# A change to a kernel

A Trainium2 kernel in Tile. Each change is traced through the code before it is run; then its result is given, and at the end why.

## The inputs

From the reference program:

~~~python
D_MODEL = 1024
BATCH = 1
SEQ = 512
DEPTH = 2
CHUNK = 64
Q_BLOCK = 128
D_MIX = D_MODEL
N_GROUPS = 4
GROUP_WIDTH = D_MIX // N_GROUPS
HEAD_DIM = 64
GROUP_HEADS = GROUP_WIDTH // HEAD_DIM
MLA_Q_LORA = D_MODEL // 4
MLA_KV_LORA = D_MODEL // 8
MLA_NOPE = HEAD_DIM
MLA_ROPE = HEAD_DIM // 2
MLA_V = HEAD_DIM
ROPE_BASE = 10000.0
DIFF_QK = HEAD_DIM // 2
IDX_HEADS = 8
IDX_DIM = 32
TOPK_MAX = 256
CONV_WIDTH = 3
NUM_BUCKETS = 32
MAX_DISTANCE = 128
N_BIAS_HEADS = 2 * GROUP_HEADS + GROUP_HEADS
NORM_EPS = 1e-6
NEG = -1e30
IN_COLS = sum(w for _, w in IN_SPLITS)
DEPTH_2 = 1
MIX_WIDTH = D_MODEL
N_HEADS = MIX_WIDTH // HEAD_DIM
N_HEADS_B = N_HEADS // 4
N_HEADS_A = N_HEADS - N_HEADS_B
WIDTH_A = N_HEADS_A * HEAD_DIM
WIDTH_B = N_HEADS_B * HEAD_DIM
DILATED_PATTERNS = ((128, 1), (512, 4), (2048, 16))
DIL_BLOCK = 128
MOBA_BLOCK = 256
MOBA_TOPK = 3
MOBA_QCHUNK = 64
N_MEM = 256
CROSS_HEADS = 4
CROSS_HEAD_DIM = D_MODEL // CROSS_HEADS
REL_BUCKETS = 32
def setup_inputs(seed=0):
    out = dict(first_inputs(seed))
    for name, value in second_inputs(seed + 1).items():
        if name != "x":
            out[name + "_2"] = value
    return out
def setup_inputs(seed=0):
    import zlib
    import numpy as np
    out = dict(_drawn_inputs(seed))
    spreads = {}
    factors = {'mla_qa_g': 8.0,
     'mla_kva_g': 7.48,
     'g_out_b_2': 3.321,
     'g_cross_2': 8.0,
     'g_mem_2': 8.0,
     'g_ffn2_2': 3.751}
    for name, (base, spread) in spreads.items():
        noise = np.random.default_rng([zlib.crc32(name.encode()), seed]).standard_normal(out[name].shape)
        drawn = base * np.exp(spread * noise) if base else spread * noise
        out[name] = __import__('jax').numpy.asarray(drawn.astype(out[name].dtype))
    for name, factor in factors.items():
        out[name] = (out[name] * factor).astype(out[name].dtype)
    return out
~~~

## The kernel

This version passes the check below. Parts that the changes do not touch are left out, as marked.

~~~python
import math
from contextlib import ExitStack
import numpy as np
import concourse.bass as bass
import concourse.tile as tile
from concourse import mybir
F32 = mybir.dt.float32
F32R = mybir.dt.float32r
I32 = mybir.dt.int32
AF = mybir.ActivationFunctionType
OP = mybir.AluOpType
AX = mybir.AxisListType
PSUM = bass.MemoryType.PSUM
DRAM = bass.MemoryType.DRAM
P = 128
S = 512
D = 1024
KT = 8
DEPTH = 2
DFF = 2816
FT = DFF // P
NMEM = 256
EPS = 1e-6
NEG = -1e30
WCH = 1024
UPITCH = 640
UCOPY = 37
_GC = {}
# ... lines 29 to 34 left out
NG = _n
YORDER = (2, 3, 0, 1, 6, 7, 4, 5)
class Net:
    def __init__(self, tc, es, A, out):
        self.tc, self.nc, self.A, self.out = tc, tc.nc, A, out
        nc = self.nc
        pool = lambda **k: es.enter_context(tc.tile_pool(**k))
# ... lines 42 to 47 left out
        self.pj = pool(name="pj", bufs=3, space=PSUM)
        self.sc = pool(name="sc", bufs=2, space=PSUM)
        self.pt = pool(name="pt", bufs=2, space=PSUM)
        self.pv = pool(name="pv", bufs=1, space=PSUM)
        self.dr = pool(name="dr", bufs=1, space=DRAM)
        self.nw, self.wmod = 0, 0
        self.banks = []
        self.ident = self.cst.tile([P, P], F32, name="ident")
        self.gain = self.cst.tile([P, NG], F32, name="gain")
        self.ones = self.cst.tile([P, 2], F32, name="ones")
# ... lines 58 to 60 left out
    def g(self, name, i=0):
        c = _GC[name][0] + i
        return self.gain[:, c:c + 1]
    def urgent(self, offset=2500):
        return self.tc.high_priority(offset=offset)
    def wload(self, src, pool=None, tag="w"):
        nc = self.nc
        n = src.shape[1]
        with self.urgent(6000):
            raw = self.wr.tile([P, WCH], F32, name="raw", tag="raw")
            w = WCH if pool is None else n
            h = (pool or self.wp).tile([P, w], F32R, name="wh", tag=tag + "h")
            l = (pool or self.wp).tile([P, w], F32R, name="wl", tag=tag + "l")
            nc.sync.dma_start(raw[:, :n], src)
            nc.scalar.activation(h[:, :n], raw[:, :n], AF.Copy)
            self.nw += 1
            eng = nc.vector if self.wmod and self.nw % self.wmod == 0 else nc.gpsimd
            eng.tensor_tensor(l[:, :n], raw[:, :n], h[:, :n], op=OP.subtract)
        return h, l
    def mm3(self, ps, a, b, start, stop):
        nc = self.nc
        nc.tensor.matmul(ps, a[0], b[0], start=start, stop=False)
        nc.tensor.matmul(ps, a[0], b[1], start=False, stop=False)
        nc.tensor.matmul(ps, a[1], b[0], start=False, stop=stop)
    def pbank(self):
        p = self.banks.pop(0) if self.banks else "pj"
        return getattr(self, p).tile([P, S], F32, name=p, tag=p)
    def proj(self, src, xs, n=S):
        ps = self.pbank()
        kts = len(xs)
        w = None
        for k in range(kts):
            if k % 8 == 0:
                w = self.wload(src[:, k * P:min(kts, k + 8) * P])
            c = slice((k % 8) * P, (k % 8 + 1) * P)
            self.mm3(ps[:, :n], (w[0][:, c], w[1][:, c]), (xs[k][0][:, :n], xs[k][1][:, :n]), k == 0, k == kts - 1)
        return ps
    def proj_tok(self, srcs, xs, width, evac, toks=4):
        ws = [self.wload(s) for s in srcs]
        kc = srcs[0].shape[1] // width
        for t in range(toks):
            ps = self.pbank()
            tt = slice(t * P, (t + 1) * P)
            for k in range(len(xs)):
                w = ws[k // kc]
                c = slice((k % kc) * width, (k % kc + 1) * width)
                self.mm3(ps[:, :width], (xs[k][0][:, tt], xs[k][1][:, tt]), (w[0][:, c], w[1][:, c]),
                         k == 0, k == len(xs) - 1)
            evac(t, ps)
    def rstd(self, w, n):
        nc = self.nc
        y = self.sm.tile([P, 16], F32, name="rsy", tag="rsy")
        t = self.sm.tile([P, 16], F32, name="rst", tag="rst")
        yy, tt = y[:, :n], t[:, :n]
        nc.vector.tensor_scalar(tt.bitcast(I32), w.bitcast(I32), 1, None, op0=OP.arith_shift_right)
        nc.vector.tensor_scalar(yy.bitcast(I32), tt.bitcast(I32), -1.0, float(0x5F3759DF - 0x400000 - 2 ** 31),
                                op0=OP.mult, op1=OP.add)
        for _ in range(3):
            nc.vector.tensor_tensor(tt, yy, yy, op=OP.mult)
# ... lines 120 to 122 left out
    def sums(self, ps, c0, tiles, toks=4):
        for t in range(toks):
            for i, q in enumerate(tiles):
                self.nc.tensor.matmul(ps[:, c0 + t:c0 + t + 1], q[:, t * P:(t + 1) * P], self.ones[:, 0:1],
                                      start=i == 0, stop=i == len(tiles) - 1)
    def meaneps(self, ps, n, dim):
        v = self.sm.tile([P, 16], F32, name="rsv", tag="rsv")
        self.nc.vector.tensor_scalar(v[:, :n], ps, 0.5 / dim, 0.5 * EPS, op0=OP.mult, op1=OP.add)
        return v
    def bank(self, pj=False):
        if pj:
            return self.pj.tile([P, S], F32, name="pj", tag="pj")
        return self.pv.tile([P, S], F32, name="pv", tag="pv")
    def bcast(self, r, c0, toks=4, pj=False):
        ps = self.bank(pj)
        for t in range(toks):
            self.nc.tensor.transpose(ps[:, t * P:(t + 1) * P], r[:, c0 + t:c0 + t + 1].to_broadcast([P, P]), self.ident)
        return ps
    def rows(self, r, c0=0, toks=4, pool=None):
        ps = self.bcast(r, c0, toks)
        R = (pool or self.ev).tile([P, S], F32, name="R", tag="R", bufs=1)
        self.nc.scalar.activation(R[:, :toks * P], ps[:, :toks * P], AF.Copy)
        return R
    def square(self, acc, src, first, dve, scale=None, n=S):
        nc = self.nc
        kw = {} if scale is None else dict(scale=scale)
        if first:
            nc.scalar.activation(acc[:, :n], src, AF.Square, **kw)
        else:
            q = self.ev.tile([P, S], F32, name="sq", tag="sq", bufs=1)
            nc.scalar.activation(q[:, :n], src, AF.Square, **kw)
            eng = nc.vector if dve else nc.gpsimd
            eng.tensor_tensor(acc[:, :n], acc[:, :n], q[:, :n], op=OP.add)
    def acc(self, name="acc"):
        return self.ev.tile([P, S], F32, name=name, tag=name, bufs=1)
    def norm(self, acc, dim=D, toks=4, pj=False):
        ps = self.bank(pj)
        self.sums(ps, 0, acc if isinstance(acc, list) else [acc], toks)
        v = self.meaneps(ps[:, :toks], toks, dim)
        return self.rstd(v[:, :toks], toks)
    def xsplit(self, src, gcol, n=S, eng=None, cst=None):
        nc = self.nc
        h = self.xhl.tile([P, S], F32R, name="xh", tag="xh")
        l = self.xhl.tile([P, S], F32R, name="xl", tag="xl")
        sc = gcol if cst is None else cst
        nc.scalar.activation(h[:, :n], src, AF.Copy, scale=sc)
        nc.vector.scalar_tensor_tensor(l[:, :n], src, sc, h[:, :n], op0=OP.mult, op1=OP.subtract)
        return h, l
    def hl(self, h, l, src, sub=None):
        nc = self.nc
        nc.scalar.activation(h, src, AF.Copy)
        (sub or nc.gpsimd).tensor_tensor(l, src, h, op=OP.subtract)
    def evt(self, tag="ev", bufs=3, pool=None):
        return (pool or self.ev).tile([P, S], F32, name=tag, tag=tag, bufs=bufs)
    def evac_hl(self, ps, R, h, l, scale=None):
        nc = self.nc
        t = self.evt()
        n = h.shape[1]
        if scale is None:
            nc.vector.tensor_tensor(t[:, :n], ps[:, :n], R[:, :n], op=OP.mult)
        else:
            nc.vector.scalar_tensor_tensor(t[:, :n], ps[:, :n], scale, R[:, :n], op0=OP.mult, op1=OP.mult)
        self.hl(h, l, t[:, :n])
    def xload(self, src, pool=None):
        t = self.evt() if pool is None else self.evt("xo", 2, pool)
        self.nc.sync.dma_start(t, src)
        return t
    def attn_pools(self, es, qk, v, npt):
        tc = self.tc
        pool = lambda **k: es.enter_context(tc.tile_pool(reuse_waits="tile", **k))
        self.ap = pool(name="ap", bufs=1)
        self.qkp = pool(name="qkp", bufs=qk)
        self.vp = pool(name="vp", bufs=v)
        self.st = pool(name="st", bufs=4)
        self.tp = pool(name="tp", bufs=3)
        self.pts = []
        for half, n in enumerate(npt):
            ts = []
            for i in range(n):
                hl = [self.ap.tile([P, 2 + 2 * half, 256], F32R, name=f"pt{c}{half}{i}") for c in "hl"]
                for t in hl:
                    self.nc.vector.memset(t[:, 1 + 2 * half, 0:P].bitcast(F32), 0.0)
                ts.append(hl)
            self.pts.append(ts)
        self.npt = 0
    def next_pt(self):
        self.npt += 1
        return [ts[self.npt % len(ts)] for ts in self.pts]
    def strip(self, dram, h, mask):
        nc = self.nc
        t = self.tp.tile([P, S], F32, name="strip", tag="strip")
        a = dram[:]
        nc.sync.dma_start(t, bass.AP(tensor=a.tensor, offset=a.offset + h * UCOPY * UPITCH + 127,
                                     ap=[[UPITCH - 32, 4], [UPITCH - 1, 32], [1, S]]))
        if mask:
            nc.gpsimd.memset(t[0:64, 448:512], NEG)
        return t
    def logits(self, q, k, r0, nr, qt):
        kn = P * (qt + 1)
        n = max(256, kn)
        ps = self.sc.tile([P, S], F32, name="sc", tag="sc")
        rr = slice(r0, r0 + nr)
        qq = slice(qt * P, (qt + 1) * P)
        self.mm3(ps[:, :n], (q[0][rr, qq], q[1][rr, qq]), (k[0][rr, :n], k[1][rr, :n]), True, True)
        return ps, kn
    def softmax(self, ps, kn, bias):
        nc = self.nc
        st = self.st.tile([P, S], F32, name="st", tag="st")
        nm = self.sm.tile([P, 2], F32, name="nm", tag="nm", bufs=8)
        nc.vector.tensor_tensor_reduce(st[:, :kn], ps[:, :kn], bias, -1.0, 3e38, OP.add, OP.min, nm[:, 0:1])
        nc.scalar.activation(st[:, :kn], st[:, :kn], AF.Exp, bias=nm[:, 0:1], scale=-1.0, accum_out=nm[:, 1:2])
        return st, nm
    def recip(self, nm):
        r = self.sm.tile([P, 1], F32, name="rl", tag="rl", bufs=8)
        self.nc.vector.reciprocal(r, nm[:, 1:2])
        return r
    def transp(self, st, qt, pt):
        nc = self.nc
        ps = self.pt.tile([P, S], F32, name="pt", tag="pt")
        kn = P * (qt + 1)
        for k in range(qt + 1):
            nc.tensor.transpose(ps[:, k * P:(k + 1) * P], st[:, k * P:(k + 1) * P], self.ident)
        v = ps[:, :kn].rearrange("p (a b) -> p a b", b=P)
        h, l = (t[:, 0:qt + 1, P * (qt % 2):P * (qt % 2 + 1)] for t in pt[qt // 2])
        nc.scalar.activation(h, v, AF.Copy)
        nc.vector.tensor_tensor(l, v, h, op=OP.subtract)
    def pvmul(self, pt, V, h):
        nc = self.nc
        ps = self.pv.tile([P, S], F32, name="pv", tag="pv")
        for half in range(2):
            n = 2 + 2 * half
            for k in range(n):
                w = V[:, k, h].rearrange("p a d -> p (a d)")
                for i in range(2):
                    nc.tensor.matmul(ps[:, 256 * half:256 * half + 256], w, pt[half][i][:, k],
                                     start=k == 0 and i == 0, stop=k == n - 1 and i == 1)
        return ps
    def pvout(self, ps, o, half, gate=False):
        nc = self.nc
        rr = slice(64 * half, 64 * half + 64)
        t = self.evt("po", 2, self.ap)
        nc.scalar.activation(t[rr], ps[64:P], AF.Copy)
        if gate:
            nc.vector.tensor_tensor(t[rr], ps[0:64], t[rr], op=OP.add)
            nc.gpsimd.tensor_tensor(o[rr], o[rr], t[rr], op=OP.mult)
        else:
            nc.vector.tensor_tensor(o[rr], ps[0:64], t[rr], op=OP.add)
    def head(self, q, k, r0, nr, bias, V, h, o, half, gate=False):
        nc = self.nc
        pt = self.next_pt()
        for qt in range(4):
            ps, kn = self.logits(q, k, r0, nr, qt)
            st, nm = self.softmax(ps, kn, bias(qt))
            r = self.recip(nm)
            nc.vector.tensor_scalar(st[:, :kn], st[:, :kn], r, None, op0=OP.mult)
            self.transp(st, qt, pt)
        ps = self.pvmul(pt, V, h)
        self.pvout(ps, o, half, gate)
    def vsplit(self, V, t, ps, heads, rcol=None, width=64):
        nc = self.nc
        v = ps[:, :heads * 64].rearrange("p (a d) -> p a d", a=heads)
        with self.urgent():
            if rcol is None:
                nc.scalar.activation(V[:, t, :, 0, :], v, AF.Copy)
                nc.vector.tensor_tensor(V[:, t, :, 1, :], v, V[:, t, :, 0, :], op=OP.subtract)
            else:
                nc.scalar.activation(V[:, t, :, 0, :], v, AF.Copy, scale=rcol)
                nc.vector.scalar_tensor_tensor(V[:, t, :, 1, :], v, rcol, V[:, t, :, 0, :], op0=OP.mult, op1=OP.subtract)
    def vtile(self):
        return self.vp.tile([P, 4, 4, 2, 64], F32R, name="V", tag="V")
    def qkt(self, name="qk"):
        t = self.qkp.tile([P, 2, S], F32R, name=name, tag="qk")
        return t[:, 0, :], t[:, 1, :]
    def qkproj(self, src, xs, R, scale=None):
        ps = self.proj(src, xs)
        h, l = self.qkt()
        with self.urgent():
            self.evac_hl(ps, R, h, l, scale)
        return h, l
    def bias_table(self, rel, oneh, add, heads, name):
        nc = self.nc
        rb = self.sm.tile([32, 16], F32, name="rb", tag="rb", bufs=1)
        nc.sync.dma_start(rb[:, :heads], rel)
        d0 = self.dr.tile([heads, UPITCH], F32, name=name + "u")
        for c0, c1 in ((0, 512), (512, UPITCH)):
# ... lines 308 to 310 left out
            ps = self.bank()
            nc.tensor.matmul(ps[:heads, :n], rb[:, :heads], oh[0:32, :n], start=True, stop=True)
            u = self.evt()
            if add is None:
                nc.vector.tensor_copy(u[:heads, :n], ps[:heads, :n])
            else:
                nc.sync.dma_start(u[:heads, :n], add[:, c0:c1])
                nc.vector.tensor_tensor(u[:heads, :n], ps[:heads, :n], u[:heads, :n], op=OP.add)
            nc.sync.dma_start(d0[:, c0:c1], u[:heads, :n])
        d1 = self.dr.tile([heads, UCOPY, UPITCH], F32, name=name)
# ... lines 321 to 323 left out
    def gate(self, src, xs, R, G):
        nc = self.nc
        ps = self.proj(src, xs)
        with self.urgent():
            nc.vector.tensor_tensor(G, ps, R, op=OP.mult)
            th = self.evt("gv", 2)
            nc.scalar.activation(th, G, AF.Tanh, scale=0.5)
            nc.vector.scalar_tensor_tensor(G, th, 1.0, G, op0=OP.add, op1=OP.mult)
    def layer(self, l, xs, acc, xold, nxt):
        with ExitStack() as es:
            return self._layer(es, l, xs, acc, xold, nxt)
    def _layer(self, es, l, xs, acc, xold, nxt):
        nc, A, tc = self.nc, self.A, self.tc
        self.attn_pools(es, 10, 2, (2, 1))
        self.gp = es.enter_context(tc.tile_pool(name="gp", bufs=8, reuse_waits="tile"))
        ap, evt = self.ap, self.evt
        W = A["w_in"][l]
        lam0 = 0.8 - 0.6 * math.exp(-0.3 * l)
        self.banks = ["pj", "pj", "pj", "sc", "sc", "pt", "pt"]
        r = self.norm(acc)
        R = self.rows(r)
        zmask = ap.tile([P, S], F32, name="zmask")
        nc.gpsimd.memset(zmask, 0.0)
        nc.gpsimd.memset(zmask[0:64, 448:512], NEG)
        rope = ap.tile([P, S], F32, name="rope")
        nc.sync.dma_start(rope, A["rope"])
        tabc = lambda t: (lambda qt: t[:, 384 - P * qt:512])
        gtile = lambda: self.gp.tile([P, S], F32, name="G", tag="G")
        qkpair = lambda t: (t[:, 0], t[:, 1])
        if l == 0:
            self.tab1 = self.bias_table(A["rel1"], A["oneh1"], None, 12, "tab1")
        Vb = self.vtile()
        self.proj_tok([A["w_bv"][l, i] for i in range(2)], xs, 256,
                      lambda t, ps: self.vsplit(Vb, t, ps, 4, r[:, t:t + 1]))
        qb, kb = [], []
        for j in range(2):
            qb.append(self.qkproj(W[3 + 2 * j], xs, R, 32 ** -0.5))
            kb.append(self.qkproj(W[4 + 2 * j], xs, R))
        lp = ap.tile([P, 4, 32], F32, name="lp")
        nc.sync.dma_start(lp, A["lam"][l:l + 1].to_broadcast([P, 4, 32]))
        lt = ap.tile([P, 2, 32], F32, name="lt")
        nc.vector.tensor_tensor(lt, lp[:, 0::2], lp[:, 1::2], op=OP.mult)
        ls = ap.tile([P, 4], F32, name="ls")
        nc.vector.tensor_reduce(ls[:, 0:2], lt, axis=AX.X, op=OP.add)
        nc.scalar.activation(ls[:, 0:2], ls[:, 0:2], AF.Exp)
        nc.vector.tensor_tensor(ls[:, 2:3], ls[:, 1:2], ls[:, 0:1], op=OP.subtract)
        nc.vector.tensor_scalar(ls[:, 2:3], ls[:, 2:3], -lam0, None, op0=OP.add)
        nlam = ls[:, 2:3]
        oB = [self.gp.tile([P, S], F32, name="o", tag="o", bufs=2) for _ in range(2)]
        for h in range(4):
            T = [tabc(self.strip(self.tab1, 2 * h + m, True)) for m in range(2)]
            pt = self.next_pt()
            for qt in range(4):
                e = []
                for m in range(2):
                    ps, kn = self.logits(qb[h // 2], kb[h // 2], 32 * (2 * (h % 2) + m), 32, qt)
                    e.append(self.softmax(ps, kn, T[m](qt)))
                r0, r1 = self.recip(e[0][1]), self.recip(e[1][1])
                nc.vector.tensor_tensor(r1, r1, nlam, op=OP.mult)
                s0, s1 = e[0][0][:, :kn], e[1][0][:, :kn]
                nc.gpsimd.tensor_scalar(s0, s0, r0, 1.0, op0=OP.mult, op1=OP.mult)
                nc.vector.scalar_tensor_tensor(s0, s1, r1, s0, op0=OP.mult, op1=OP.add)
                self.transp(e[0][0], qt, pt)
            self.pvout(self.pvmul(pt, Vb, h), oB[h // 2], h % 2)
        qi = [self.qkproj(W[m], xs, R) for m in range(2)]
        ps = self.proj(W[2], xs)
        ki = self.qkp.tile([P, 2, S], F32R, name="ki", tag="qk")
        kr = gtile()
        wi = ap.tile([P, 4, 8], F32, name="wi")
        with self.urgent():
            t = evt()
            nc.vector.tensor_tensor(t, ps, R, op=OP.mult)
            nc.scalar.activation(ki[0:32, 0], t[0:32], AF.Copy)
            nc.vector.tensor_tensor(ki[0:32, 1], t[0:32], ki[0:32, 0], op=OP.subtract)
            for gq in range(1, 4):
                nc.gpsimd.dma_start(ki[32 * gq:32 * gq + 32], ki[0:32])
            pw = self.bank(True)
            for q in range(4):
                nc.tensor.transpose(pw[:, 8 * q:8 * q + 8], t[32:40, q * P:(q + 1) * P], self.ident[32:40, 32:40])
            nc.vector.tensor_scalar(wi[:].rearrange("p a b -> p (a b)"), pw[:, 0:32], 1.0 / 16, None, op0=OP.mult)
            u = evt()
            nc.vector.tensor_tensor(kr[64:96], t[64:96], rope[64:96], op=OP.mult)
            nc.vector.tensor_tensor(u[64:96], t[96:P], rope[96:P], op=OP.mult)
            nc.vector.tensor_tensor(kr[64:96], kr[64:96], u[64:96], op=OP.add)
        sel = [None] + [ap.tile([P, P * (qt + 1)], F32, name=f"sel{qt}") for qt in (1, 2, 3)]
        m8 = ap.tile([P, 8], F32, name="m8")
        kk = qkpair(ki)
        for qt in (1, 2, 3):
            a = sel[qt]
            for h in range(8):
                ps, kn = self.logits(qi[h // 4], kk, 32 * (h % 4), 32, qt)
                s = self.st.tile([P, S], F32, name="st", tag="st")
                nc.scalar.activation(s[:, :kn], ps[:, :kn], AF.Relu)
                nc.vector.scalar_tensor_tensor(a, s[:, :kn], wi[:, qt, h:h + 1],
                                               zmask[:, 384 - P * qt:512] if h == 0 else a, op0=OP.mult, op1=OP.add)
        cq = [gtile() for j in range(3)]
        sq = [evt() for j in range(3)]
        for j in range(3):
            ps = self.proj(W[7 + j], xs)
            with self.urgent():
                nc.vector.tensor_tensor(cq[j], ps, R, op=OP.mult)
                nc.scalar.activation(sq[j], cq[j], AF.Square)
        with self.urgent(1000):
            ps = self.bank(True)
            self.sums(ps, 0, sq[0:2])
            self.sums(ps, 4, sq[2:3])
            v = self.sm.tile([P, 16], F32, name="rsv", tag="rsv")
            nc.vector.tensor_scalar(v[:, 0:4], ps[:, 0:4], 0.5 / 256, 0.5 * EPS, op0=OP.mult, op1=OP.add)
            nc.vector.tensor_scalar(v[:, 4:8], ps[:, 4:8], 0.5 / 128, 0.5 * EPS, op0=OP.mult, op1=OP.add)
            rl = self.rstd(v[:, :8], 8)
        G = [None] * 8
        def gates(ms):
            for m in ms:
                G[m] = gtile()
                self.gate(W[14 + m], xs, R, G[m])
        gates((2, 3))
        cn = []
        for j in range(3):
            if j != 1:
                Rl = self.bcast(rl, 4 * (j // 2), pj=True)
            gcol = self.g(f"qa{l}", j) if j < 2 else self.g(f"kva{l}")
            nc.vector.scalar_tensor_tensor(cq[j], cq[j], gcol, Rl, op0=OP.mult, op1=OP.mult)
            h, lo = self.qkt()
            self.hl(h, lo, cq[j])
            cn.append((h, lo))
        gates((0, 1))
        ps = self.pv.tile([P, S], F32, name="pv", tag="pv")
        for j in range(2):
            q = evt("po", 2, self.ap)
            nc.scalar.activation(q, oB[j], AF.Square)
            for t in range(4):
                nc.tensor.matmul(ps[:, 8 * j + 2 * t:8 * j + 2 * t + 2], q[:, t * P:(t + 1) * P], self.half2, start=True, stop=True)
        v = self.meaneps(ps[:, 0:16], 16, 64)
        rs = self.rstd(v[:, :16], 16)
        for j in range(2):
            ex = evt("po", 2, self.ap)
            nc.vector.tensor_copy(ex[:].rearrange("p (a d) -> p a d", d=64),
                                  rs[:, 8 * j:8 * j + 8].unsqueeze(2).to_broadcast([P, 8, 64]))
            ps = self.pv.tile([P, S], F32, name="pv", tag="pv")
            for t in range(4):
                nc.tensor.transpose(ps[:, t * P:(t + 1) * P], ex[:, t * P:(t + 1) * P], self.ident)
            nc.vector.scalar_tensor_tensor(oB[j], oB[j], self.g(f"sub{l}"), ps, op0=OP.mult, op1=OP.mult)
            nc.gpsimd.tensor_tensor(G[2 + j], G[2 + j], oB[j], op=OP.mult)
        wkv = self.wload(A["w_ukv"][l])
        kA = [self.qkp.tile([P, 2, S], F32R, name="kA", tag="qk") for i in range(4)]
        for i in range(4):
            nc.scalar.activation(kA[i][64:96, 0], kr[64:96], AF.Copy)
            nc.gpsimd.tensor_tensor(kA[i][64:96, 1], kr[64:96], kA[i][64:96, 0], op=OP.subtract)
        for i in range(2):
            psk = self.pj.tile([P, S], F32, name="pj", tag="pj")
            c = slice(i * P, (i + 1) * P)
            self.mm3(psk, (wkv[0][:, c], wkv[1][:, c]), cn[2], True, True)
            with self.urgent():
                for j in range(2):
# ... lines 478 to 481 left out
        for t in range(4):
            ps = self.pj.tile([P, S], F32, name="pj", tag="pj")
            tt = slice(t * P, (t + 1) * P)
            self.mm3(ps[:, :256], (cn[2][0][:, tt], cn[2][1][:, tt]), (wkv[0][:, 256:512], wkv[1][:, 256:512]), True, True)
            self.vsplit(Va, t, ps, 4)
        wq = self.wload(A["w_uq"][l])
        qA = []
        for h in range(4):
            ps = self.pj.tile([P, S], F32, name="pj", tag="pj")
            for k in range(2):
                c = slice((k * 4 + h) * P, (k * 4 + h + 1) * P)
                self.mm3(ps, (wq[0][:, c], wq[1][:, c]), cn[k], k == 0, k == 1)
            qh = self.qkt()
            with self.urgent():
                t, u = evt(), evt()
                nc.vector.scalar_tensor_tensor(t[0:96], ps[0:96], 96 ** -0.5, rope[0:96], op0=OP.mult, op1=OP.mult)
                nc.vector.scalar_tensor_tensor(u[64:96], ps[96:P], 96 ** -0.5, rope[96:P], op0=OP.mult, op1=OP.mult)
                nc.vector.tensor_tensor(t[64:96], t[64:96], u[64:96], op=OP.add)
                self.hl(qh[0][0:96], qh[1][0:96], t[0:96])
            qA.append(qh)
        for h in range(4):
            self.head(qA[h], qkpair(kA[h]), 0, 96, tabc(zmask), Va, h, G[h // 2], h % 2, True)
        for qt in (1, 2, 3):
            a = sel[qt]
# ... lines 506 to 513 left out
        for j in range(2):
            qc.append(self.qkproj(W[10 + 2 * j], xs, R, 0.125))
            kc.append(self.qkproj(W[11 + 2 * j], xs, R))
        gates((4, 5))
        for h in range(4):
            T = self.strip(self.tab1, 8 + h, True)
            def bias(qt):
                s = T[:, 384 - P * qt:512]
                if qt == 0:
                    return s
                b = self.st.tile([P, S], F32, name="bs", tag="bs", bufs=1)
                nc.gpsimd.tensor_tensor(b[:, :P * (qt + 1)], s, sel[qt], op=OP.add)
                return b[:, :P * (qt + 1)]
            self.head(qc[h // 2], kc[h // 2], 64 * (h % 2), 64, bias, Vc, h, G[4 + h // 2], h % 2, True)
        for j in range(2):
            y = gtile()
# ... lines 530 to 533 left out
            u = ap.tile([P, S + 2], F32, name="cu", tag="cu", bufs=1)
            with self.urgent():
                nc.vector.tensor_tensor(y, psh, y, op=OP.mult)
                nc.gpsimd.memset(u[:, 0:2], 0.0)
                nc.gpsimd.tensor_tensor(u[:, 2:], y, R, op=OP.mult)
            nc.gpsimd.tensor_scalar(y, u[:, 0:S], self.g(f"conv{l}", j), 1.0, op0=OP.mult, op1=OP.mult)
            for w in (1, 2):
                nc.vector.scalar_tensor_tensor(y, u[:, w:w + S], self.g(f"conv{l}", 2 * w + j), y, op0=OP.mult, op1=OP.add)
            nc.gpsimd.tensor_tensor(y, y, R, op=OP.mult)
            psb = self.proj(W[22 + 4 * j], xs)
            with self.urgent():
                nc.vector.tensor_tensor(y, psb, y, op=OP.mult)
            gd = evt()
            self.gate(W[23 + 4 * j], xs, R, gd)
            nc.gpsimd.tensor_tensor(y, y, gd, op=OP.mult)
            G[6 + j] = y
        ys = [self.xsplit(G[m], None, cst=0.5 * (1.0 - lam0) if m in (2, 3) else 0.5) for m in YORDER[:6]]
        self.wout(A["w_out"][l], A["w_outb"][l], ys,
                  lambda: [self.xsplit(G[m], None, cst=0.5) for m in YORDER[6:]], xold, nxt, gtile)
    def wout(self, w, wb, ys, rest, xold, nxt, tile):
        nc = self.nc
        xn = []
        for m in range(4):
            xo = self.xload(xold[m])
            xn.append(tile())
            ps = self.proj(w[m, :, 0:6 * P], ys)
            with self.urgent():
                nc.vector.tensor_tensor(xn[m], xo, ps, op=OP.add)
        ys = ys + rest()
        wb = self.wload(wb)
        for m in range(4, 8):
            xo = self.xload(xold[m])
            xn.append(tile())
            ps = self.proj(w[m], ys)
            with self.urgent():
                nc.vector.tensor_tensor(xn[m], xo, ps, op=OP.add)
                nxt(m, xn[m])
            m -= 4
            ps = self.pbank()
            for k in range(2):
                c = slice((m * 2 + k) * P, (m * 2 + k + 1) * P)
                self.mm3(ps, (wb[0][:, c], wb[1][:, c]), ys[6 + k], k == 0, k == 1)
            with self.urgent():
                nc.vector.tensor_tensor(xn[m], xn[m], ps, op=OP.add)
                nxt(m, xn[m])
    def ffn(self, wgu, wdown, xs, R, xold, nxt, renorm=None, last=None, mid=None):
        nc, tc = self.nc, self.tc
        self.wmod = 3
        with ExitStack() as es:
            hp = es.enter_context(tc.tile_pool(name="hid", bufs=1, reuse_waits="tile"))
            hs = []
            self.banks = ["pj", "pj", "pj", "sc", "sc", "pt", "pt"] * 8
            for j in range(FT):
                psg = self.proj(wgu[j, 0], xs)
                with self.urgent():
# ... lines 589 to 591 left out
                    nc.scalar.activation(th, p, AF.Tanh, scale=0.5)
                    nc.vector.scalar_tensor_tensor(p, th, 1.0, p, op0=OP.add, op1=OP.mult)
                psu = self.proj(wgu[j, 1], xs)
                h = hp.tile([P, S], F32R, name=f"hh{j}")
                l = hp.tile([P, S], F32R, name=f"hl{j}")
                with self.urgent():
                    nc.vector.tensor_tensor(p, psu, p, op=OP.mult)
                    self.hl(h, l, p)
                hs.append((h, l))
            if mid is not None:
                mid()
            for m in range(8):
# ... lines 604 to 606 left out
                if last is not None and m == KT - 1:
                    break
                ps = self.proj(wdown[m], hs)
                with self.urgent():
                    t = self.evt()
                    nc.vector.scalar_tensor_tensor(t, ps, 0.25, R, op0=OP.mult, op1=OP.mult)
                    xn = self.evt("xn", 2, hp)
                    nc.vector.tensor_tensor(xn, t, xo, op=OP.add)
                    nxt(m, xn)
            if last is not None:
                ws = [self.wload(wdown[m][:, k * P:min(FT, k + 8) * P]) for k in range(0, FT, 8)]
                outs = []
                for i in range(2):
                    c = slice(i * S // 2, (i + 1) * S // 2)
                    ps = self.pbank()
                    for k in range(FT):
                        w, b = ws[k // 8], slice((k % 8) * P, (k % 8 + 1) * P)
                        self.mm3(ps[:, c], (w[0][:, b], w[1][:, b]), (hs[k][0][:, c], hs[k][1][:, c]), k == 0, k == FT - 1)
                    with self.urgent():
                        t = self.evt()
                        nc.vector.scalar_tensor_tensor(t[:, c], ps[:, c], 0.25, R[:, c], op0=OP.mult, op1=OP.mult)
                        nc.vector.tensor_tensor(t[:, c], t[:, c], xo[:, c], op=OP.add)
                        nxt(m, t, c)
                        outs.append(last(c))
                for f in outs:
                    f()
            self.banks = []
    def memstats(self, mp):
        nc, A = self.nc, self.A
        macc = mp.tile([P, NMEM], F32, name="macc")
        ms = []
        for k in range(4):
            t = self.evt()
            nc.sync.dma_start(t, A["mem"][k])
            h = mp.tile([P, S], F32R, name=f"mh{k}")
            l = mp.tile([P, S], F32R, name=f"ml{k}")
            for i in range(2):
                c = slice(i * NMEM, (i + 1) * NMEM)
                gcol = self.g("mem", 2 * k + i)
                self.square(macc, t[:, c], k + i == 0, True, n=NMEM)
                nc.scalar.activation(h[:, c], t[:, c], AF.Copy, scale=gcol)
                nc.vector.scalar_tensor_tensor(l[:, c], t[:, c], gcol, h[:, c], op0=OP.mult, op1=OP.subtract)
                ms.append((h[:, c], l[:, c]))
        rm = self.norm(macc, toks=2)
        rk = self.cst.tile([P, 2], F32, name="rk")
        nc.vector.tensor_copy(rk, rm[:, 0:2])
        ps = self.bcast(rk, 0, 2)
        nc.scalar.activation(macc, ps[:, :NMEM], AF.Copy)
        return ms, rk, macc
    def memory(self, ms, rm, Rm):
        nc, A = self.nc, self.A
        for n in range(2):
            pss = [self.pj.tile([P, S], F32, name="pj", tag="pj") for t in range(2)]
            for k in range(KT):
                if k % 2 == 0:
                    w = self.wload(A["w_cvv"][n, k // 2])
                c = slice((k % 2) * S, (k % 2 + 1) * S)
                for t in range(2):
                    tt = slice(t * P, (t + 1) * P)
                    self.mm3(pss[t], (ms[k][0][:, tt], ms[k][1][:, tt]), (w[0][:, c], w[1][:, c]), k == 0, k == KT - 1)
            for t in range(2):
                with self.urgent():
# ... lines 669 to 673 left out
    def mix(self, xs, acc, xold, nxt):
        with ExitStack() as es:
            return self._mix(es, xs, acc, xold, nxt)
    def _mix(self, es, xs, acc, xold, nxt):
# ... lines 678 to 680 left out
        op = es.enter_context(self.tc.tile_pool(name="op", bufs=8, reuse_waits="tile"))
        otile = lambda: op.tile([P, S], F32, name="o", tag="o")
        mp = es.enter_context(self.tc.tile_pool(name="msp", bufs=1, reuse_waits="tile"))
        self.banks = ["pj", "pj", "pj", "sc", "sc", "pt", "pt"]
        r = self.norm(acc)
        R = self.rows(r)
        o = []
        for g in range(4):
            V = self.vtile()
# ... lines 690 to 692 left out
            for j in range(2):
                qs.append(self.qkproj(A["w_qk2"][4 * g + 2 * j], xs, R, 0.125))
                ks.append(self.qkproj(A["w_qk2"][4 * g + 2 * j + 1], xs, R))
            if g == 0:
                mem = self.memstats(mp)
            if g in (0, 3):
                sacc = self.acc()
            for j in range(2):
                oo = otile()
                o.append(oo)
                for i in range(2):
                    T = self.strip(self.tab2, 4 * g + 2 * j + i, False)
# ... lines 705 to 719 left out
    def cross(self, xs, acc, xold, nxt):
        nc, A, tc = self.nc, self.A, self.tc
        with ExitStack() as es:
            pool = lambda **k: es.enter_context(tc.tile_pool(reuse_waits="tile", **k))
# ... lines 724 to 727 left out
            R = self.rows(r)
            ys = []
            for h in range(4):
                kT = ap.tile([P, 2, 2, NMEM], F32R, name="ckt", tag="ckt", bufs=2)
                vv = ap.tile([P, 2, 2, NMEM], F32R, name="cvt", tag="cvt", bufs=2)
# ... lines 733 to 736 left out
                for j in range(2):
                    ps = self.proj(A["w_cq"][2 * h + j], xs)
                    t = ap.tile([P, 2, S], F32R, name="cqt", tag="cqt", bufs=4)
                    with self.urgent():
                        self.evac_hl(ps, R, t[:, 0], t[:, 1], 1.0 / 16)
                    q.append((t[:, 0], t[:, 1]))
                pth = ap.tile([P, 2, S], F32R, name="cpth", tag="cpth", bufs=2)
                ptl = ap.tile([P, 2, S], F32R, name="cptl", tag="cptl", bufs=2)
                for qt in range(4):
                    ps = self.sc.tile([P, S], F32, name="sc", tag="sc")
                    qq = slice(qt * P, (qt + 1) * P)
                    for k in range(2):
                        self.mm3(ps[:, :NMEM], (q[k][0][:, qq], q[k][1][:, qq]), (kT[:, 0, k], kT[:, 1, k]), k == 0, k == 1)
                    nm = self.sm.tile([P, 2], F32, name="nm", tag="nm", bufs=8)
                    st = stp.tile([P, NMEM], F32, name="cst", tag="cst")
                    nc.vector.tensor_reduce(nm[:, 0:1], ps[:, :NMEM], axis=AX.X, op=OP.max, negate=True)
                    nc.scalar.activation(st, ps[:, :NMEM], AF.Exp, bias=nm[:, 0:1], scale=1.0, accum_out=nm[:, 1:2])
                    rl = self.recip(nm)
                    nc.gpsimd.tensor_scalar(st, st, rl, 1.0, op0=OP.mult, op1=OP.mult)
                    pt = self.pt.tile([P, S], F32, name="pt", tag="pt")
                    for k in range(2):
                        nc.tensor.transpose(pt[:, k * P:(k + 1) * P], st[:, k * P:(k + 1) * P], self.ident)
                    v = pt[:, :NMEM].rearrange("p (a b) -> p a b", b=P)
                    nc.scalar.activation(pth[:, :, qq], v, AF.Copy)
                    nc.vector.tensor_tensor(ptl[:, :, qq], v, pth[:, :, qq], op=OP.subtract)
                for j in range(2):
                    c = slice(j * P, (j + 1) * P)
                    ps = self.pv.tile([P, S], F32, name="pv", tag="pv")
                    for k in range(2):
                        self.mm3(ps, (vv[:, 0, k, c], vv[:, 1, k, c]), (pth[:, k], ptl[:, k]), k == 0, k == 1)
                    yh = ap.tile([P, S], F32R, name=f"yh{2 * h + j}")
                    yl = ap.tile([P, S], F32R, name=f"yl{2 * h + j}")
                    nc.scalar.activation(yh, ps, AF.Copy)
                    nc.vector.tensor_tensor(yl, ps, yh, op=OP.subtract)
                    ys.append((yh, yl))
            for m in range(8):
                xo = self.xload(xold[m], ap)
                ps = self.proj(A["w_co"][m], ys)
                with self.urgent():
                    xn = self.evt("xn", 2, ap)
                    nc.vector.tensor_tensor(xn, ps, xo, op=OP.add)
                    nxt(m, xn)
    def run(self, stop=None):
        nc, A = self.nc, self.A
        self.half2 = self.cst.tile([P, 2], F32, name="half2")
# ... lines 782 to 784 left out
        gf1 = self.cst.tile([P, 8], F32, name="gf1")
        cf, c1 = _GC["final"][0], _GC["ffn1"][0]
        nc.vector.tensor_tensor(gf1, self.gain[:, cf:cf + 8], self.gain[:, c1:c1 + 8], op=OP.mult)
        X = [A["x"]] + [self.out if stop == i else self.dr.tile([KT, P, S], F32, name=f"xs{i}") for i in range(1, 6)]
        def prep(gname, store, two=False):
# ... lines 790 to 792 left out
            def f(m, x):
                n = box["n"] = box.get("n", 0) + 1
                gcol = gname(m) if callable(gname) else self.g(gname, m)
                box["xs"][m] = self.xsplit(x, gcol)
                self.square(box["acc"], x, n == 1, n == KT)
                if two:
                    self.square(box["acc2"], x, n == 1, n == KT, scale=self.g("final", m))
                if store is not None:
                    nc.sync.dma_start(store[m], x)
            return box, f
        b = {"acc": self.acc(), "xs": []}
        with self.tc.tile_pool(name="xin", bufs=8, reuse_waits="tile") as xi:
            ts = []
            for m in range(KT):
                t = xi.tile([P, S], F32, name="xi")
                nc.sync.dma_start(t, A["x"][m])
                b["xs"].append(self.xsplit(t, self.g("norm0", m)))
                ts.append(t)
            for m in range(KT):
                self.square(b["acc"], ts[m], m == 0, True)
        b1, f = prep("norm1", X[1])
        self.layer(0, b["xs"], b["acc"], X[0], f)
        if stop == 1:
            return
        b2, f = prep(lambda m: gf1[:, m:m + 1], X[2], True)
        self.layer(1, b1["xs"], b1["acc"], X[1], f)
        if stop == 2:
            return
        with self.tc.tile_pool(name="r0p", bufs=1, reuse_waits="tile") as rp:
# ... lines 822 to 825 left out
            nc.vector.tensor_scalar(v[:, 4:8], v[:, 0:4], EPS, None, op0=OP.mult)
            nc.vector.scalar_tensor_tensor(v[:, 4:8], ps[:, 4:8], 0.5 / D, v[:, 4:8], op0=OP.mult, op1=OP.add)
            r = self.rstd(v[:, :8], 8)
            R1 = self.rows(r, 4)
            R0 = self.rows(r, 0, pool=rp)
            def renorm(m, x):
                nc.vector.scalar_tensor_tensor(x, x, self.g("final", m), R0, op0=OP.mult, op1=OP.mult)
            def mid():
                self.tab2 = self.bias_table(A["rel2"], A["oneh2"], A["add2"], 16, "tab2")
# ... lines 835 to 838 left out
        with self.tc.tile_pool(name="kvp", bufs=1, reuse_waits="tile") as kv:
            self.memK = kv.tile([P, 8, NMEM], F32, name="mk")
            self.memV = kv.tile([P, 2, D], F32, name="mv")
# ... lines 842 to 849 left out
        R = self.rows(self.norm(b5["acc"]))
        acc = self.acc()
        with self.tc.tile_pool(name="fin", bufs=1, reuse_waits="tile") as fp:
            xg = fp.tile([P, KT, S], F32, name="xg")
            sq = fp.tile([P, S], F32, name="sqlast")
            def nxt(m, x, c=slice(0, S)):
                if m == KT - 1:
                    nc.scalar.activation(sq[:, c], x[:, c], AF.Square)
                else:
                    self.square(acc, x, m == 0, False)
                nc.scalar.activation(xg[:, m, c], x[:, c], AF.Copy, scale=self.g("final2", m))
            def last(c):
# ... lines 862 to 864 left out
                R = self.evt("gv", 2)
                nc.scalar.activation(R[:, :n], ps[:, :n], AF.Copy)
                def out():
                    for m in range(KT):
                        eng = nc.gpsimd if m % 3 == 2 else nc.vector
                        eng.tensor_tensor(xg[:, m, c], xg[:, m, c], R[:, :n], op=OP.mult)
                        if m % 2:
                            nc.sync.dma_start(self.out[m - 1:m + 1, :, c].rearrange("k p s -> p k s"), xg[:, m - 1:m + 1, c])
                return out
            self.ffn(A["w_gu2"], A["w_d2"], b5["xs"], R, X[5], nxt, last=last)
def program(tc, A, out, stop=None):
    with ExitStack() as es:
        Net(tc, es, A, out).run(stop)
def _bucket1(rel):
    n = np.abs(rel)
    nf = np.maximum(n, 8).astype(np.float32)
    large = 8 + (np.log(nf / np.float32(8)) / np.float32(math.log(16)) * np.float32(8)).astype(np.int32)
    large = np.minimum(large, 15)
    return np.where(rel > 0, 16, 0) + np.where(n < 8, n, large)
def _bucket2(dist):
    n = np.maximum(dist, 0)
    nf = np.maximum(n, 1).astype(np.float32)
    large = 16 + (np.log(nf / np.float32(16)) / np.float32(math.log(128)) * np.float32(16)).astype(np.int32)
    large = np.minimum(large, 31)
    return np.where(n < 16, n, large)
# ... lines 890 to 910 left out
def _fm(w, cols=None):
    if cols is not None:
        w = w[:, cols]
    k, m = w.shape
    return np.ascontiguousarray(w.reshape(k // P, P, m // P, P).transpose(2, 1, 0, 3)).reshape(m // P, P, k)
def _tm(w, chunks):
    k, m = w.shape
    kc = k // P // chunks
    return np.ascontiguousarray(w.reshape(chunks, kc, P, m).transpose(0, 2, 1, 3)).reshape(chunks, P, kc * m)
_OFF = {}
# ... lines 921 to 926 left out
def layout(inp):
    I = {k: np.asarray(v) for k, v in inp.items()}
    A = dict(_constants())
# ... lines 930 to 945 left out
    O = _OFF
# ... lines 947 to 992 left out
def build(arrays, stop=None):
    import concourse.bacc as bacc
    nc = bacc.Bacc("TRN2", target_bir_lowering=False, num_devices=1)
    A = {k: nc.dram_tensor(f"in_{k}_dram", v.shape, mybir.dt.from_np(v.dtype), kind="ExternalInput").ap()
         for k, v in arrays.items()}
    out = nc.dram_tensor("out_0_dram", (KT, P, S), F32, kind="ExternalOutput").ap()
    with tile.TileContext(nc, schedule_with_timeline_sim=True) as tc:
        program(tc, A, out, stop)
    return nc
def kernel(**inputs):
    from concourse.bass_utils import run_bass_kernel_spmd
    arrays = layout(inputs)
    nc = build(arrays)
    r = run_bass_kernel_spmd(nc, [{f"in_{k}_dram": v for k, v in arrays.items()}], core_ids=[0])
    got = r.results[0]["out_0_dram"]
    return np.ascontiguousarray(got.reshape(D, S).T)[None]
~~~

## The check

Each version is built for the chip and then run in the instruction-level simulator with its race detector on. The run must end, and the outputs must be finite and agree with the reference within bounds. A version can fail by a data race, a semaphore race, a deadlock, NaN or inf, wrong values, a read of memory that it has not written, or a refusal by the build. The simulator fills memory that was never written with NaN and refuses most reads of bytes that still belong to an earlier tile. Tile gives a tile its slot at its first write; tiles of one tag take their slots in the order in which the code first writes them, while other ready work may be reordered; a deadlock over slots is found when the kernel is built.

## Change 1, to the kernel above

~~~diff
--- before.py
+++ after.py
@@ -220,10 +220,12 @@
     def logits(self, q, k, r0, nr, qt):
         kn = P * (qt + 1)
         n = max(256, kn)
-        ps = self.sc.tile([P, S], F32, name="sc", tag="sc")
+        if qt != 1:
+            self.scb = self.sc.tile([P, S], F32, name="sc", tag="sc")
+        ps = self.scb[:, 256:512] if qt == 1 else self.scb[:, 0:n]
         rr = slice(r0, r0 + nr)
         qq = slice(qt * P, (qt + 1) * P)
-        self.mm3(ps[:, :n], (q[0][rr, qq], q[1][rr, qq]), (k[0][rr, :n], k[1][rr, :n]), True, True)
+        self.mm3(ps, (q[0][rr, qq], q[1][rr, qq]), (k[0][rr, :n], k[1][rr, :n]), True, True)
         return ps, kn
     def softmax(self, ps, kn, bias):
         nc = self.nc
@@ -373,17 +375,20 @@
         for h in range(4):
             T = [tabc(self.strip(self.tab1, 2 * h + m, True)) for m in range(2)]
             pt = self.next_pt()
-            for qt in range(4):
-                e = []
+            for qts in ((0, 1), (2,), (3,)):
+                e = {}
                 for m in range(2):
-                    ps, kn = self.logits(qb[h // 2], kb[h // 2], 32 * (2 * (h % 2) + m), 32, qt)
-                    e.append(self.softmax(ps, kn, T[m](qt)))
-                r0, r1 = self.recip(e[0][1]), self.recip(e[1][1])
-                nc.vector.tensor_tensor(r1, r1, nlam, op=OP.mult)
-                s0, s1 = e[0][0][:, :kn], e[1][0][:, :kn]
-                nc.gpsimd.tensor_scalar(s0, s0, r0, 1.0, op0=OP.mult, op1=OP.mult)
-                nc.vector.scalar_tensor_tensor(s0, s1, r1, s0, op0=OP.mult, op1=OP.add)
-                self.transp(e[0][0], qt, pt)
+                    for qt in qts:
+                        ps, kn = self.logits(qb[h // 2], kb[h // 2], 32 * (2 * (h % 2) + m), 32, qt)
+                        e[m, qt] = self.softmax(ps, kn, T[m](qt))
+                for qt in qts:
+                    kn = P * (qt + 1)
+                    r0, r1 = self.recip(e[0, qt][1]), self.recip(e[1, qt][1])
+                    nc.vector.tensor_tensor(r1, r1, nlam, op=OP.mult)
+                    s0, s1 = e[0, qt][0][:, :kn], e[1, qt][0][:, :kn]
+                    nc.gpsimd.tensor_scalar(s0, s0, r0, 1.0, op0=OP.mult, op1=OP.mult)
+                    nc.vector.scalar_tensor_tensor(s0, s1, r1, s0, op0=OP.mult, op1=OP.add)
+                    self.transp(e[0, qt][0], qt, pt)
             self.pvout(self.pvmul(pt, Vb, h), oB[h // 2], h % 2)
         qi = [self.qkproj(W[m], xs, R) for m in range(2)]
         ps = self.proj(W[2], xs)
@@ -410,12 +415,22 @@
         kk = qkpair(ki)
         for qt in (1, 2, 3):
             a = sel[qt]
-            for h in range(8):
-                ps, kn = self.logits(qi[h // 4], kk, 32 * (h % 4), 32, qt)
+            kn = P * (qt + 1)
+            nb = 2 if qt == 1 else 1
+            qq = slice(qt * P, (qt + 1) * P)
+            for i in range(0, 8, nb):
+                hs = (i // 2, i // 2 + 4) if nb == 2 else (i,)
+                ps = self.sc.tile([P, S], F32, name="sc", tag="sc")
+                rr = slice(32 * (hs[0] % 4), 32 * (hs[0] % 4) + 32)
+                for j, h in enumerate(hs):
+                    q = qi[h // 4]
+                    self.mm3(ps[:, j * kn:(j + 1) * kn], (q[0][rr, qq], q[1][rr, qq]), (kk[0][rr, :kn], kk[1][rr, :kn]),
+                             True, True)
                 s = self.st.tile([P, S], F32, name="st", tag="st")
-                nc.scalar.activation(s[:, :kn], ps[:, :kn], AF.Relu)
-                nc.vector.scalar_tensor_tensor(a, s[:, :kn], wi[:, qt, h:h + 1],
-                                               zmask[:, 384 - P * qt:512] if h == 0 else a, op0=OP.mult, op1=OP.add)
+                nc.scalar.activation(s[:, :nb * kn], ps[:, :nb * kn], AF.Relu)
+                for j, h in enumerate(hs):
+                    nc.vector.scalar_tensor_tensor(a, s[:, j * kn:(j + 1) * kn], wi[:, qt, h:h + 1],
+                                                   zmask[:, 384 - P * qt:512] if h == 0 else a, op0=OP.mult, op1=OP.add)
         cq = [gtile() for j in range(3)]
         sq = [evt() for j in range(3)]
         for j in range(3):
~~~

### Trace

1. The diff, hunk by hunk.
 - `logits`: a fresh `sc` tile is taken only for qt != 1 and kept as `self.scb`. qt=0 uses columns 0:256, qt=1 uses columns 256:512 of that tile, and qt=2 and 3 use 0:384 and 0:512. `mm3` now receives the already cut view.
 - The B-head loop: qt is grouped as (0,1), (2,), (3,). `e` becomes a dict keyed (m, qt), and up to four `st` and four `nm` tiles are live.
 - The indexer loop: it no longer calls `logits`. For qt=1 two heads share one `sc` bank, one `Relu` covers 512 columns, and two DVE accumulations follow.

2. Which tile does qt=1 find in `self.scb`? In `head`, `for qt in range(4)` calls `logits` with 0, then 1, and between them come only `softmax`, `recip`, `tensor_scalar` and `transp`. `transp` takes tag `pt`, not `sc`. In the B loop the order is m=0: qt 0, 1, then m=1: qt 0, 1, so each m takes its own tile and its qt=1 follows directly. The indexer, which began at qt=1 and would have met a stale tile, now allocates for itself. No printed caller reaches qt=1 without its own qt=0. Lines 705 to 719 of `_mix` are left out, so that caller is not judged.

3. Do the shapes fit? For qt=1, kn=256 and n=256. The view 256:512 is 256 wide, the moving operand is `k[0][rr, :256]`, and `ps[:, :kn]` is all of the view. For qt=0, kn=128 and n=256, and softmax reads 128 of the 256 written columns. For qt=3, n=512 is exactly one 2 KiB bank. Every column read has been written by its own group.

4. Does the second `start=True` in a bank damage the first result? For a B head the PE writes columns 0:256 with three matmuls, the last with `stop=True`, then three into 256:512. The Trainium skill's PSUM page says that `first_mm` clears the bits over the bank, not the data, and that only an unfinished group loses by it. The first group is complete before the second opens, since matmuls start and complete in program order. Could the scheduler interleave the six matmuls, most of all in the indexer, where nothing reads between the groups? They are traced at one priority into one tile, and same-bank TensorE pairs keep queue order. The groups stay whole.

5. Is queue order enough for the PE? The exception is two TensorE writes from different row tiles of one tiling mode into one bank quadrant, which the PSUM page names as a collision.
 - In the B loop, rows start at `32 * (2 * (h % 2) + m)`. For h=1, m=1 that is 96 for both qt=0 and qt=1; m=0 (row 64) is in the other tile.
 - In `head`, `r0` and `nr` are fixed for the call: 0 and 96 for A, 0 or 64 with 64 rows for C.
 - In the indexer, `hs` is (0,4), (1,5), (2,6), (3,7). `h % 4` agrees inside each pair, so the starts are 0/0, 32/32, 64/64 and 96/96, and `rr` taken from `hs[0]` is right for `hs[1]` as well.
 Had the pairs been (0,1), rows 0 and 32 would have met in one bank; they are not.

6. DVE against PE in the shared bank: the softmax of qt=0 reads 0:128 while the qt=1 matmuls want 256:512 in the same quadrants. A collision goes by bank, not by column. Both accesses are to one tile, and the tracker makes a two-engine pair on one bank wait in program order. The qt=1 matmuls therefore follow the qt=0 `tensor_tensor_reduce`. This costs overlap, not correctness.

7. Can slots run out? `st` has bufs=4.
 - In the first B group, the `st` tiles are (0,0), (0,1), (1,0), (1,1), which fill slots 0 to 3. None needs a fifth before release: `transp` of `e[0,0]` and the `scalar_tensor_tensor` reading `e[1,0]` need no further `st` tile.
 - The qt=2 tiles then wait for slots that come free through those instructions.
 - `nm` holds 4 of 8 and `rl` takes pairs out of 8. `pt` is used one transpose at a time, with the evacuation into `self.pts` freeing it.
 - `tp` has 3 slots and one B head holds 2 strips. The next head's second strip waits only for this head's qt=3 softmax.
 The chain has no cycle.

8. Does the longer life of an `sc` slot close one? `scb` is held until the qt=1 softmax. For the B heads, both m tiles fill both slots, and each drains by `softmax` with strips already loaded. For the C heads the qt=1 bias reads `sel[1]`. Its scores come from indexer `sc` tiles, which the code writes earlier, and those are first written earlier. The finishing lines 506 to 513 are left out. In `head`, qt=2 can take the other slot while qt=1 waits; its release does not feed qt=1's logits. The `bs` tag with one buffer is written for qt=1 before qt=2, in code order.

9. B-loop arithmetic. For qt=1, `kn = P * (qt + 1)` is recomputed to 256, so the `kn` left over from tracing the other qt is not used. `s0` and `s1` come from the same qt. `r1` is multiplied by `nlam` once per qt. `transp(e[0, qt][0], qt, pt)` writes `pt[0]` columns 0:128 for qt=0 and 128:256 for qt=1. The zero-filled part of `pts` remains untouched. Each (m, qt) value is the same as before.

10. Indexer trips. For qt=1, i=0, hs=(0,4): columns 0:256 and 256:512 are filled, `Relu` writes `s[:, :512]`, the first `scalar_tensor_tensor` seeds `a` from `zmask[:, 256:512]` because h == 0, and the next adds `s[:, 256:512]` with `wi[:, 1, 4:5]`. The middle trip i=4 gives (2,6), the last i=6 gives (3,7). All eight heads are covered once and h=0 is first. For qt=2, nb=1 and kn=384, with i=0..7 and hs=(i,). For qt=3, kn=512. `q = qi[h // 4]` picks entry 0 or 1. Every operand is SBUF on DVE, and PSUM is read by ACT, which is legal.

11. The order of the sum for qt=1 changes to 0,4,1,5,2,6,3,7. Could this change the selection made from `sel`? It moves scores by fp32 rounding only, so just a near tie at the cut could flip. `-1e30` cells are still masked. This is a small numerical risk, not a demonstrated error.

12. Do new local names harm later code? `q`, `rr`, `qq`, `hs`, `nb` and `kn` do not replace `r`, `R`, `W` or `xs`. The later printed uses of `q` assign it first. The callables built before this place use none of them.

13. Weighing. No step found a fault. The riskiest new access is two accumulation groups in one `sc` bank. It is closed by `rr = slice(32 * (hs[0] % 4), ...)` with pairs `i // 2, i // 2 + 4`, which keeps one row tile per bank, and by PE order together with complete groups. What remains is the unseen caller in `_mix` and a near tie in the selection. The forecast is a pass.

Verdict before the run: it passes the check (chance of passing: 88 in 100).

### Result

The version passed the check.

## Why change 1 passed

A near version failed with a data race:

~~~text
PsumBankConflict: PSUM bank conflict (core 0): PE WRITE(sc_1202) and the earlier PE WRITE(sc_1202) both use PSUM bank 3, partitions 0-31, and nothing orders them: the earlier instruction is PE instruction #458 and engine PE is only synchronized with PE instructions through #440. PSUM collision: two Tensor Engine matmuls from different row tiles (stationary operands at SBUF partitions 0 and 32, tiling mode 32x128) write the same PSUM bank quadrant (partitions 0-127 and 0-127) without ordering. The PE array runs different row tiles of one tiling mode concurrently; on trn2 this is NRT error 1004 (PSUM_COLLISION) at 4 or more fp32 columns per matmul and silently wrong sums at 1-2 columns.
[cut]
~~~

From that version to this one:

~~~diff
--- before.py
+++ after.py
@@ -419,15 +419,16 @@
             nb = 2 if qt == 1 else 1
             qq = slice(qt * P, (qt + 1) * P)
-            for h0 in range(0, 8, nb):
+            for i in range(0, 8, nb):
+                hs = (i // 2, i // 2 + 4) if nb == 2 else (i,)
                 ps = self.sc.tile([P, S], F32, name="sc", tag="sc")
-                for h in range(h0, h0 + nb):
-                    rr = slice(32 * (h % 4), 32 * (h % 4) + 32)
+                rr = slice(32 * (hs[0] % 4), 32 * (hs[0] % 4) + 32)
+                for j, h in enumerate(hs):
                     q = qi[h // 4]
-                    self.mm3(ps[:, (h - h0) * kn:(h - h0 + 1) * kn], (q[0][rr, qq], q[1][rr, qq]),
-                             (kk[0][rr, :kn], kk[1][rr, :kn]), True, True)
+                    self.mm3(ps[:, j * kn:(j + 1) * kn], (q[0][rr, qq], q[1][rr, qq]), (kk[0][rr, :kn], kk[1][rr, :kn]),
+                             True, True)
                 s = self.st.tile([P, S], F32, name="st", tag="st")
                 nc.scalar.activation(s[:, :nb * kn], ps[:, :nb * kn], AF.Relu)
-                for h in range(h0, h0 + nb):
-                    nc.vector.scalar_tensor_tensor(a, s[:, (h - h0) * kn:(h - h0 + 1) * kn], wi[:, qt, h:h + 1],
+                for j, h in enumerate(hs):
+                    nc.vector.scalar_tensor_tensor(a, s[:, j * kn:(j + 1) * kn], wi[:, qt, h:h + 1],
                                                    zmask[:, 384 - P * qt:512] if h == 0 else a, op0=OP.mult, op1=OP.add)
         cq = [gtile() for j in range(3)]
~~~

The riskiest place is the indexer's shared bank at `qt == 1`, where two `mm3` groups write `ps[:, 0:256]` and `ps[:, 256:512]` of one `sc` tile with no reader between them. `hs = (i // 2, i // 2 + 4)` gives (0,4), (1,5), (2,6), (3,7). Since `h % 4` agrees inside a pair, the single `rr` starts at 0, 32, 64 or 96 for both heads.

The rule comes from the Trainium skill's PSUM page and from the message: matmuls of different row tiles of one tiling mode may not write one bank quadrant at once, and queue order does not prevent it. The near version took `h` from `h0` to `h0 + 1` and computed `rr` per head. Its message names `sc_1202`, bank 3 and stationary operands at partitions 0 and 32; the earlier write is PE instruction #458, while PE is synchronized with its own instructions only through #440. The message does not name the heads; the pair is likely (0,1) or (4,5), both of which give rows 0 and 32.

The shared tile in `logits` holds too. Qt 0 and 1 of a head use the same `r0`, and each B-loop `m` takes its own tile. The qt=0 softmax read is kept apart from the qt=1 matmuls by the tile dependency on the bank. A second `start=True` clears bits, not the first group's finished data.

The trace in hindsight. The forecast was right. Step 5 decided it: it worked out all four pairs, and named rows 0 and 32 as what would have met in one bank with pairs (0,1), which is the near version's failure. Step 4 leaned on scheduler behaviour for whole groups, and step 2 left the `_mix` caller unjudged because its lines are left out. The pass settles both for this build in the simulator, together with the slot questions of steps 7 and 8 and the summation order of step 11 on the tested inputs. Other inputs with a near tie in the selection, and a chip run, are not run.

To carry over. When a change packs several small-K matmuls into one PSUM bank, compute the stationary operand's start partition for each pair that shares the bank: equal starts keep one row tile, while different starts in one tiling mode that write the same bank quadrant need more than queue order even if the columns are disjoint.
